# A change to a kernel

A Trainium2 kernel in raw Bass for eight cores. Each change is traced through the code before it is run; then its result is given, and at the end why.

## The inputs

From the reference program:

~~~python
D_MODEL = 1024
BATCH = 16
SEQ = 2048
DEPTH = 2
HEAD_DIM = 64
ROPE_THETA = 10000.0
BLOCK = 128
NORM_EPS = 1e-6
NEG_INF = -1e30
DA_HEADS = D_MODEL // (2 * HEAD_DIM)
DA_QK = DA_HEADS * 2 * HEAD_DIM
DA_V = DA_HEADS * 2 * HEAD_DIM
WINDOW = 128
SW_HEADS = D_MODEL // HEAD_DIM
SW_KV_HEADS = 4
SW_GROUP = SW_HEADS // SW_KV_HEADS
FFN_HIDDEN = ((8 * D_MODEL // 3 + 255) // 256) * 256
N_A = DEPTH // 2
N_B = DEPTH - N_A
def setup_inputs(seed: int = 0) -> dict:
    key = jax.random.key(seed)
    ks = jax.random.split(key, 24)
    f32 = jnp.float32
    def w(k, shape, fan_in):
        return jax.random.normal(k, shape, f32) * (fan_in ** -0.5)
    def gain(k, shape):
        return 1.0 + 0.02 * jax.random.normal(k, shape, f32)
    x = jax.random.normal(ks[0], (BATCH, SEQ, D_MODEL), f32)
    offset = jax.random.randint(ks[1], (BATCH, 1), 0, 4096, dtype=jnp.int32)
    positions = jnp.arange(SEQ, dtype=jnp.int32)[None, :] + offset
    return {
        'x': x,
        'positions': positions,
        'attn_norm': gain(ks[2], (DEPTH, D_MODEL)),
        'ffn_norm': gain(ks[3], (DEPTH, D_MODEL)),
        'w_gate_up': w(ks[4], (DEPTH, D_MODEL, 2 * FFN_HIDDEN), D_MODEL),
        'w_down': w(ks[5], (DEPTH, FFN_HIDDEN, D_MODEL), FFN_HIDDEN),
        'da_w_qkv': w(ks[6], (N_A, D_MODEL, 2 * DA_QK + DA_V), D_MODEL),
        'da_q_norm': gain(ks[7], (N_A, 2, HEAD_DIM)),
        'da_k_norm': gain(ks[8], (N_A, 2, HEAD_DIM)),
        'da_lambda': 0.1 * jax.random.normal(ks[9], (N_A, 4, HEAD_DIM), f32),
        'da_subln': gain(ks[10], (N_A, 2 * HEAD_DIM)),
        'da_w_o': w(ks[11], (N_A, DA_V, D_MODEL), DA_V),
        'kv_norm': gain(ks[12], (D_MODEL,)),
        'w_kv': w(ks[13], (D_MODEL, 2 * SW_KV_HEADS * HEAD_DIM), D_MODEL),
        'k_norm': gain(ks[14], (HEAD_DIM,)),
        'sw_w_q': w(ks[15], (N_B, D_MODEL, SW_HEADS * HEAD_DIM), D_MODEL),
        'sw_q_norm': gain(ks[16], (N_B, HEAD_DIM)),
        'sw_sinks': 0.5 * jax.random.normal(ks[17], (N_B, SW_HEADS), f32),
        'sw_w_o': w(ks[18], (N_B, SW_HEADS * HEAD_DIM, D_MODEL), SW_HEADS * HEAD_DIM),
    }
~~~

## The kernel

This version passes the check below. Parts that the changes do not touch are left out, as marked.

~~~python
import math
from contextlib import ExitStack
import numpy as np
import concourse.bass as bass
import concourse.mybir as mybir
from concourse.bass_utils import run_bass_kernel_spmd
F32 = mybir.dt.float32
BF16 = mybir.dt.bfloat16
I32 = mybir.dt.int32
ALU = mybir.AluOpType
AF = mybir.ActivationFunctionType
AX = mybir.AxisListType
D = 1024
S_LEN = 2048
NSEQ = 2
T = 512
NST = 4
NMT = S_LEN // T
NT = NSEQ * NMT
HID = 2816
NHC = 22
NDN = 11
EPS = 1e-6
NRING = 5
NX = 12
NSTG = 4
LAMBDA_INIT = 0.8 - 0.6 * math.exp(-0.3 * 0)
P_AN0, P_AN1, P_FN0, P_FN1, P_KVN = 0, 8, 16, 24, 32
P_QN0, P_KN0, P_SUB, P_KN1, P_QN1 = 40, 41, 42, 43, 44
P_SINK = 45
P_LAM = 61
P_INVF = 61 + 256
NPC = P_INVF + 1
C_ID, C_MCUR, C_MPREV, C_BONES, C_OMEAN, C_RPERM = 0, 128, 256, 384, 512, 640
NCC = 768
SLABS = ["qk%d" % n for n in range(8)] + ["v0_%d_%d" % (hf, q) for hf in range(2) for q in range(2)]
SLABS += ["wo0_%d" % n for n in range(4)] + ["gu0_%d" % i for i in range(NHC)] + ["dn0_%d" % k for k in range(NDN)]
SLABS += ["k1"] + ["q1_%d" % n for n in range(4)] + ["v1"] + ["wo1_%d" % n for n in range(4)]
SLABS += ["gu1_%d" % i for i in range(NHC)] + ["dn1_%d" % k for k in range(NDN)]
NSLAB = len(SLABS)
SLAB_ID = {s: i for i, s in enumerate(SLABS)}
def layers(s):
    return s < NT, s >= 1
def job_order(s):
    l0, l1 = layers(s)
    a = [(0, j) for j in range(16 if s == 0 else 8)] if l0 else []
    b = [(1, j) for j in range(10)] if l1 else []
    if l0 and l1:
        out = a[:5] + b[:5] + a[5:6] + b[5:8] + a[6:7] + b[8:] + a[7:]
    else:
        out = a + b
    return out, [(2, j) for j in range(8, 16)] if s + 1 < NT else []
NZ = [len(job_order(s)[0]) for s in range(NT + 1)]
JOBS = [job_order(s)[0] + job_order(s)[1] for s in range(NT + 1)]
JB = [sum(len(j) for j in JOBS[:s]) for s in range(NT + 2)]
def job_tile(s, k):
    return s + (0, -1, 1)[JOBS[s][k][0]]
def raw_banks():
    bank, before, held = [], [], {}
    for s in range(NT + 1):
        for k in range(len(JOBS[s])):
            n = JB[s] + k
            b = (0, 1, 4, 2)[k % 4] if k < NZ[s] else n % 2
            bank.append(b)
            before.append(held.get(b))
            held[b] = n
    return bank, before
RAW, RAW_BEFORE = raw_banks()
STAT = (2, 1, 7, 7)
def n_values(s):
    l0, l1 = layers(s)
    return (4 if l1 else 0) + (8 if l0 else 0)
VB = [sum(n_values(q) for q in range(s)) for s in range(NT + 2)]
def swa_units(mt):
    units = []
    for st in range(NST):
        blks = [(st * 128, st, C_MPREV)] if 4 * mt + st > 0 else []
        blks.append((128 + st * 128, st + 1, C_MCUR))
        for g in range(2):
            for bi, blk in enumerate(blks):
                units.append((st, g, bi == 0, bi == len(blks) - 1) + blk)
    return units
def att_steps(u):
    return [(h, j) for h in range(8) for j in range(4 * (u % NMT) + 4)]
def prob_bases():
    bw, ba, n = [], [], 0
    for s in range(NT + 1):
        l0, l1 = layers(s)
        bw.append(n)
        n += len(swa_units((s - 1) % NMT)) if l1 else 0
        ba.append(n)
        n += len(att_steps(s)) if l0 else 0
    return bw, ba
PBW, PBA = prob_bases()
def norm_order():
    order = [(0, 0)]
    for s in range(NT + 1):
        l0, l1 = layers(s)
        order += [(3, s - 1)] if l1 else []
        if l0:
            order += [(1, s)] + ([(0, s + 1)] if s + 1 < NT else []) + [(2, s)]
    return {k: i for i, k in enumerate(order)}
def mask_counts():
    out, n = [], 0
    for s in range(NT + 1):
        l0, l1 = layers(s)
        for _ in swa_units((s - 1) % NMT) if l1 else []:
            n += 1
            out.append((n, True))
        for h, j in att_steps(s) if l0 else []:
            diag = j >= 4 * (s % NMT)
            n += int(diag)
            out.append((n, diag))
    return out
def front_steps(s):
    return {NMT - 1: 47}.get(s % NMT, 18) if all(layers(s)) else 0
def score_banks():
    banks, free, held = [], [], {}
    for s in range(NT + 1):
        l0, l1 = layers(s)
        pairs = [(5, 6)] * len(swa_units((s - 1) % NMT)) if l1 else []
        if l0:
            n = front_steps(s)
            pairs += [(5, 6)] * n + [((5, 6), (7, 5), (6, 7))[k % 3] for k in range(len(att_steps(s)) - n)]
        for p in pairs:
            banks.append(p)
            free.append(tuple(held.get(b, 0) for b in p))
            for half, b in enumerate(p):
                held[b] = 2 * len(banks) - 1 + half
    return banks, free
SBANK, SFREE = score_banks()
MASKED = mask_counts()
NORD = norm_order()
COST = {"raw": 0.87, "bon": 0.22, "rot": 0.22, "sS": 0.22, "sAV": 0.48, "S": 0.22, "AV": 0.48, "t1": 0.35, "t0": 0.35, "ss": 0.22,
        "wo1": 0.87, "g1": 0.87, "u1": 0.87, "wo0": 1.73, "dn1": 2.4, "dn0": 2.4, "nm": 0.7, "g0": 1.73, "u0": 1.73}
def cost(it):
    if it[0] == "gap":
        return it[1]
    if it[0] == "vv":
        return 0.87
    return COST.get(it[0], 0.0)
def weave(a, b):
    ta, tb = sum(map(cost, a)) or 1.0, sum(map(cost, b)) or 1.0
    out, i, j, ca, cb = [], 0, 0, 0.0, 0.0
    while i < len(a) or j < len(b):
        if j == len(b) or (i < len(a) and ca / ta <= cb / tb):
            ca += cost(a[i])
            out.append(a[i])
            i += 1
        else:
            cb += cost(b[j])
            out.append(b[j])
            j += 1
    return [it for it in out if it[0] != "gap"]
def norm_items(k, done_with_sums):
    return done_with_sums + [("rst", k)] + [("nm", k, c) for c in range(8)]
def late_values(s):
    return [("vv", 1, v, hf) for v in (6, 7) for hf in range(2)] if all(layers(s)) else []
def z_items(s):
    l0, l1 = layers(s)
    n = NZ[s]
    vals = ([("vv", 0, st, 0) for st in range(NST)] if l1 else []) + ([("vv", 1, v, hf) for v in range(8) for hf in range(2)] if l0 else [])
    out = []
    chunks = [("nm", 2, c) for c in range(8)]
    if l1 and not l0:
        out += [("ss", 2, 7), ("rst", 2)] + chunks
    for k in range(n + 3):
        if k < n:
            out += [("raw", k, 0), ("raw", k, 1)]
        if 0 <= k - 1 < n:
            out.append(("bon", k - 1))
        if l0 and l1:
            if k == 0:
                out += [("ss", 2, 7), ("rst", 2)]
            if 1 <= k < 4:
                out += chunks[3 * k - 3:3 * k]
        if k >= n and vals:
            out.append(vals.pop(0))
        if 0 <= k - 3 < n:
            out.append(("rot", k - 3))
        if k >= n and vals:
            out.append(vals.pop(0))
    late = len(late_values(s))
    out, vals = out + vals[:3], vals[3:len(vals) - late]
    units = []
    if l1:
        nu = len(swa_units((s - 1) % NMT))
        for k in range(nu + 2):
            if k < nu:
                units.append(("sS", k, 0))
            if 0 <= k - 1 < nu:
                units.append(("smk", k - 1))
            if k >= 2:
                units.append(("sAV", k - 2))
            if k < nu:
                units.append(("sS", k, 1))
    return out + weave(units, vals) + ([("halo",)] if l1 else [])
def x_items(s):
    l0, l1 = layers(s)
    att, dense, up = [], [], []
    if l0:
        steps = att_steps(s)
        for k in range(len(steps) + 2):
            whole = k >= front_steps(s)
            if k < len(steps):
                att += [("S", k, 0), ("S", k, 1)] if whole else [("S", k, 0)]
            if 0 <= k - 1 < len(steps) and steps[k - 1][1] >= 4 * (s % NMT):
                att.append(("mk", k - 1))
            if k >= 2:
                h, j = steps[k - 2]
                if j == 0 and h > 0:
                    att.append(("gap", 0.8))
                att.append(("AV", k - 2))
                if j == 1 and h % 2 == 0 and h > 0:
                    att.append(("tail", h // 2 - 1))
            if k < len(steps) and not whole:
                att.append(("S", k, 1))
            if k < 2:
                att += late_values(s)[2 * k:2 * k + 2]
    if l1:
        dense += [("gap", 1.0)] + [("t1", st) for st in range(NST)] + [("gap", 2.0)]
        for o in range(8):
            dense.append(("wo1", o, 0))
            if o > 0:
                dense.append(("ss", 3, o - 1))
            dense += [("wo1", o, 1), ("sq", 3, o)]
        dense += norm_items(3, [("gap", 2.5), ("ss", 3, 7), ("gap", 2.0)])
        for i in range(NHC):
            up += [("g1", i, 0), ("g1", i, 1), ("u1", i, 0), ("u1", i, 1)]
    m = 1 + max((att.index(it) for it in late_values(s)), default=-1)
    n = att.index(("S", front_steps(s), 0)) if att else 0
    return att[:m] + weave(att[m:n], dense) + weave(att[n:], up)
def y_items(s):
    l0, l1 = layers(s)
    nxt = s + 1 < NT
    a, b = [], []
    if l1:
        for o in range(8):
            b += [("dn1", o, 0), ("dn1", o, 1), ("xo", o)]
            if o < 4 and l0:
                b.append(("xr", 4 + o))
    if l0:
        if not l1:
            a += [("xr", 4 + o) for o in range(4)]
        a += [("gap", 6.0), ("tail", 3), ("gap", 5.0)] + [("t0", st) for st in range(NST)] + [("gap", 4.0)]
        for o in range(8):
            a.append(("wo0", o))
            if o > 0:
                a.append(("ss", 1, o - 1))
            a.append(("sq", 1, o))
        a += [("gap", 1.0)] + norm_items(1, [("ss", 1, 7)]) + [("gap", 2.0)]
        if nxt:
            a[a.index(("t0", 3)) + 1:a.index(("t0", 3)) + 1] = [("pos",)] + [("xs", c) for c in range(4)]
    out = weave(a, b)
    if not l0:
        return out
    early = []
    for i in range(NHC):
        early.append(("g0", i))
        if nxt:
# ... lines 261 to 267 left out
        if nxt:
            if 2 <= i < 6:
                early += [("ss", 0, 2 * (i - 2)), ("ss", 0, 2 * (i - 2) + 1)]
            if i == 5:
                early.append(("rst", 0))
            if 6 <= i < 10:
                early += [("nm", 0, 2 * (i - 6)), ("nm", 0, 2 * (i - 6) + 1)]
# ... lines 275 to 278 left out
    for o in range(8):
        late += [("dn0", o, 0), ("dn0", o, 1)]
        if o > 0:
            late.append(("ss", 2, o - 1))
        late.append(("sq", 2, o))
    keys = []
    for k in range(NZ[s], len(JOBS[s]), 2):
        keys += [("raw", k, 0), ("raw", k, 1), ("gap", 2.5), ("bon", k), ("raw", k + 1, 0), ("raw", k + 1, 1), ("gap", 2.5), ("bon", k + 1)]
        keys += [("gap", 4.5), ("rot", k), ("gap", 4.5), ("rot", k + 1), ("gap", 4.5)]
    return out + weave(keys, late)
PROLOGUE = [("xl", c) for c in range(4)] + [("xs", c) for c in range(4)] + [("pos",)] + [("tab", k) for k in range(18)]
for _c in range(8):
    PROLOGUE += [("sq", 0, _c), ("ss", 0, _c)]
PROLOGUE += [("cast", 0), ("cast", 1), ("rst", 0)] + [("nm", 0, c) for c in range(8)] + [("cast", n) for n in range(2, NRING)]
ITEMS = [z_items(s) + x_items(s) + y_items(s) for s in range(NT + 1)]
def item_slabs(s, it):
    kind = it[0]
# ... lines 296 to 302 left out
    if kind in ("wo0", "wo1"):
        return [(s, "%s_%d" % (kind, it[1] // 2))]
    if kind in ("g0", "u0", "g1", "u1"):
        return [(s, "gu%s_%d" % (kind[1], it[1]))]
    if kind in ("dn0", "dn1"):
# ... lines 308 to 310 left out
def load_order():
    order = []
    for s in range(NT + 1):
        for it in ITEMS[s]:
            order += [k for k in item_slabs(s, it) if k not in order[-400:]]
    return order
LOADS = load_order()
LOAD_ID = {k: n for n, k in enumerate(LOADS)}
CASTS = [name for s, name in LOADS if s == (0 if name in SLABS[:SLAB_ID["k1"]] else 1)]
CAST_ID = {name: m for m, name in enumerate(CASTS)}
FIRST_L1 = SLAB_ID["k1"]
def is_cast(n):
    s, name = LOADS[n]
    return s == (0 if SLAB_ID[name] < FIRST_L1 else 1)
# ... lines 325 to 327 left out
        for i, it in enumerate(ITEMS[s]):
# ... lines 329 to 338 left out
CAST_AT = cast_places()
SLAB_GAIN = {"k1": P_KVN, "v1": P_KVN}
SLAB_GAIN.update(("q1_%d" % n, P_AN1) for n in range(4))
def build_program():
# ... lines 343 to 345 left out
    dr["x"] = nc.dram_tensor("x", [NT, 128, 8, T], F32, kind="ExternalInput").ap()
    dr["pos"] = nc.dram_tensor("pos", [NSEQ, S_LEN], I32, kind="ExternalInput").ap()
    dr["w"] = nc.dram_tensor("w", [NSLAB, 128, 2048], F32, kind="ExternalInput").ap()
    dr["params"] = nc.dram_tensor("params", [128, NPC], F32, kind="ExternalInput").ap()
    dr["consts"] = nc.dram_tensor("consts", [128, NCC], F32, kind="ExternalInput").ap()
    out_d = nc.dram_tensor("out", [NT, 128, 8, T], F32, kind="ExternalOutput").ap()
    wscr = nc.dram_tensor("wscr", [NSLAB, 128, 2048], BF16).ap()
    def sb(name, shape, dt):
        return es.enter_context(nc.sbuf_tensor(name, shape, dt))
    def sem(name):
        return es.enter_context(nc.semaphore(name))
# ... lines 357 to 359 left out
    hA = sb("hA", [128, 8, T], BF16)
# ... lines 361 to 363 left out
    hid = sb("hid", [128, NHC, T], BF16)
# ... lines 365 to 367 left out
    PT = [sb("PT%d" % i, [128, 1024], BF16) for i in range(3)]
# ... lines 369 to 372 left out
    gate = [sb("gate%d" % i, [128, T], F32) for i in range(2)]
# ... lines 374 to 393 left out
    ps = es.enter_context(nc.psum_tensor("ps", [128, 8 * 512], F32))
# ... lines 395 to 414 left out
    a_v, a_p, a_oln, a_ors, a_par, a_cw = sem("a_v"), sem("a_p"), sem("a_oln"), sem("a_ors"), sem("a_par"), sem("a_cw")
    a_tr = [sem("a_tr0"), sem("a_tr1")]
    a_sg = [sem("a_sg0"), sem("a_sg1")]
# ... lines 418 to 422 left out
    d_sg1, d_cw, d_mask = sem("d_sg1"), sem("d_cw"), sem("d_mask")
    d_hid = [sem("d_hid0"), sem("d_hid1")]
    g_init, g_t1, g_rope, g_halo = sem("g_init"), sem("g_t1"), sem("g_rope"), sem("g_halo")
    def bank(b, c0=0, n=512):
        return ps[:, b * 512 + c0: b * 512 + c0 + n]
    def cc(off, n=128):
        return cbf[:, off:off + n]
    def slab_view(n, stride):
        return ring[n % NRING][:].rearrange("p (kc n) -> p kc n", n=stride)
    def xc(t, c):
        return xb[:, (8 * t + c) % NX, :]
    def x_loads(t, c):
        return sum(1 for q in range(t + 1) for k in range(8) if (8 * q + k) % NX == (8 * t + c) % NX)
    def x_ready(t, c):
        return x_in[(8 * t + c) % NX], 16 * x_loads(t, c)
    def x_free(t, c):
        n = x_loads(t, c) - 1
        return (x_out[(8 * t + c) % NX], 16 * n) if n else None
# ... lines 441 to 450 left out
        l1 = s >= 1
# ... lines 452 to 473 left out
    def rot_bank(s, k):
        return 5 + (JB[s] + k) % 2 if k < NZ[s] else 2
    def rope_done(n):
        return (d_rope, (n + 1) // 2), (g_rope, n // 2)
    def rot_free(n):
        return (d_rope, (n + 1) // 2) if n % 2 else (d_t2, n)
    def rope_row(s, k):
        l, j = JOBS[s][k]
        if l == 1:
            return K1T[:, j, 128:640] if j < 2 else q1T[:, j - 2, :]
        tok0 = (job_tile(s, k) % NMT) * T
        return hC[:, j, :] if j < 8 else KT0[:, j - 8, tok0:tok0 + T]
    def halo_count(t):
        return 2 * (t - t // NMT)
    def pe_program(pe):
        arrived = set()
        def weights(s, name):
            n = LOAD_ID[(s, name)]
            if n not in arrived:
                arrived.add(n)
                if is_cast(n):
                    pe.wait_ge(a_cw, CAST_ID[name] + 1)
                    pe.wait_ge(d_cw, CAST_ID[name] + 1)
                else:
                    pe.wait_ge(ring_in[n % NRING], in_value[n])
            return n
        def project(s, name, colo, act, b, kcs=range(8), h_in=None):
            sv = slab_view(weights(s, name), 256)
            for kc in kcs:
                if h_in:
                    pe.wait_ge(h_in[0], h_in[1] + kc + 1)
                mm = pe.matmul(bank(b), lhsT=sv[:, kc, colo:colo + 128], rhs=act[:, kc, :], start=(kc == 0), stop=(kc == 7))
            return mm
        def stats(t, k, c):
            n = 8 * NORD[(k, t)] + c
            pe.wait_ge(a_sq, n + 1)
            pe.matmul(bank(STAT[k]), lhsT=cc(C_OMEAN), rhs=sqn[n % 2][:], start=(c == 0), stop=(c == 7)).then_inc(p_ss, 1)
        def raw(s, k, half):
            n = JB[s] + k
            l, j = JOBS[s][k]
            b = RAW[n]
            if half == 0:
                if RAW_BEFORE[n] is not None:
                    pe.wait_ge(d_qn, RAW_BEFORE[n] + 1)
                if k < 4 and s > 0:
                    if b == 4:
                        pe.wait_ge(d_res[0], 16 * s - 1)
                    elif b == 2:
                        pe.wait_ge(*rot_free(JB[s]))
                if k == NZ[s] and s > 0:
                    pe.wait_ge(d_res[1], 16 * s)
                if l != 1 and (k == 0 or k == NZ[s]):
                    pe.wait_ge(d_h[0], 8 * (job_tile(s, k) + 1))
            kcs = range(4 * half, 4 * half + 4)
            if l != 1:
                mm = project(s + l // 2, "qk%d" % (j // 2), (j % 2) * 128, hA, b, kcs)
            elif j < 2:
                mm = project(s, "k1", j * 128, hB, b, kcs, h_in=(d_h[2], 8 * (s - 1)) if j == 0 else None)
            else:
                mm = project(s, "q1_%d" % ((j - 2) // 2), (j % 2) * 128, hB, b, kcs)
            if half:
                mm.then_inc(p_raw, 1)
        def bones(s, k):
            n = JB[s] + k
            pe.wait_ge(a_qsq, n + 1)
            if n >= 1:
                pe.wait_ge(a_qln, n)
            pe.matmul(bank(3), lhsT=cc(C_BONES), rhs=sqj[n % 2][:], start=True, stop=True).then_inc(p_bon, 1)
        def rotate(s, k):
            n = JB[s] + k
            pe.wait_ge(d_qn, n + 1)
            b = rot_bank(s, k)
            if k >= NZ[s]:
                if n >= 1:
                    pe.wait_ge(*rot_free(n))
            elif n >= 2:
                pe.wait_ge(*rot_free(n - 1))
                if k < 2 and b == 5 and s > 0:
                    pe.wait_ge(d_res[0], 16 * s)
            pe.matmul(bank(b), lhsT=cc(C_RPERM), rhs=qnb[n % 3][:], start=True, stop=True).then_inc(p_rot, 1)
        def values(s, l0, i, half):
            v = i + (4 if l0 and s >= 1 else 0)
            b = (7, 0, 1)[v % 3]
            if half == 0:
                if v >= 3:
                    pe.wait_ge(a_v, VB[s] + v - 2)
                elif v > 0:
                    last = max(n for n in range(JB[s], JB[s] + NZ[s]) if RAW[n] == b)
                    pe.wait_ge(d_qn, last + 1)
            if l0:
                sv = slab_view(weights(s, "v0_%d_%d" % (i // 4, half)), 512)
                st = i % 4
                for kc in range(4):
                    mm = pe.matmul(bank(b), lhsT=hA[:, 4 * half + kc, st * 128:(st + 1) * 128], rhs=sv[:, kc, :],
                                   start=(half == 0 and kc == 0), stop=(half == 1 and kc == 3))
                if half:
                    mm.then_inc(p_v, 1)
            else:
                sv = slab_view(weights(s, "v1"), 256)
                for kc in range(8):
                    mm = pe.matmul(bank(b, 0, 256), lhsT=hB[:, kc, i * 128:(i + 1) * 128], rhs=sv[:, kc, 0:256],
                                   start=(kc == 0), stop=(kc == 7))
                mm.then_inc(p_v, 1)
        def window_scores(s, ui, half):
            step = PBW[s] + ui
            st, g, first, last, kc0, vblk, moff = swa_units((s - 1) % NMT)[ui]
            if ui == 0 and half == 0:
                for w in rope_done(JB[s] + max(JOBS[s].index((1, j)) for j in range(10)) + 1):
                    pe.wait_ge(*w)
                for n in (JB[s] + NZ[s] - 1, JB[s] + NZ[s]):
                    pe.wait_ge(*rot_free(n))
                if (s - 1) % NMT > 0:
                    pe.wait_ge(g_halo, halo_count(s - 1))
            if SFREE[step][half]:
                pe.wait_ge(a_p, SFREE[step][half])
            p0 = 64 * half
            pe.matmul(bank(SBANK[step][half]).rearrange("p (a b) -> p a b", a=4), lhsT=K1T[p0:p0 + 64, g, kc0:kc0 + 128],
                      rhs=q1T[p0:p0 + 64, 4 * g:4 * g + 4, st * 128:(st + 1) * 128], start=True, stop=True,
                      tile_position=(p0, 0)).then_inc(p_sc, 1)
        def window_values(s, ui):
            step = PBW[s] + ui
            st, g, first, last, kc0, vblk, moff = swa_units((s - 1) % NMT)[ui]
            pt = PT[step % 3]
            pe.wait_ge(d_mask, MASKED[step][0])
            if ui == 0:
                pe.wait_ge(a_v, VB[s] + 4)
                pe.wait_ge(d_qn, JB[s] + NZ[s])
            for half in range(2):
                for i in range(4):
                    hd = 4 * (2 * g + half) + i
                    b, q = divmod(hd, 6)
                    if first and q == 0 and 4 * (s - 1) + st > 0:
                        pe.wait_ge(d_ob1, 3 * (4 * (s - 1) + st - 1) + b + 1)
                    p0 = half * 512 + i * 128
                    mm = pe.matmul(bank(2 + b, q * 68, 65), lhsT=pt[:, p0:p0 + 128], rhs=V1[:, vblk, 2 * g + half, 0:65],
                                   start=first and q == 0, stop=last, skip_group_check=True)
            mm.then_inc(p_av, 1)
        def scores(u, k, half):
            mt = u % NMT
            h, j = att_steps(u)[k]
            step = PBA[u] + k
            st0 = max(0, j - 4 * mt)
            N = (NST - st0) * 128
            if k == 0 and half == 0:
                for w in rope_done(JB[u] + NZ[u]):
                    pe.wait_ge(*w)
            if SFREE[step][half]:
                pe.wait_ge(a_p, SFREE[step][half])
            if k == front_steps(u) + 1 and half == 0:
                pe.wait_ge(a_v, VB[u + 1])
                if u > 0:
                    pe.wait_ge(d_h[3], 8 * u)
            p0 = 64 * half
            pe.matmul(bank(SBANK[step][half], 0, N), lhsT=KT0[p0:p0 + 64, h, j * 128:(j + 1) * 128], rhs=hC[p0:p0 + 64, h, st0 * 128:T],
                      start=True, stop=True, tile_position=(p0, 0)).then_inc(p_sc, 1)
        def attend(u, k):
            mt = u % NMT
            h, j = att_steps(u)[k]
            step = PBA[u] + k
            st0 = max(0, j - 4 * mt)
            pt = PT[step % 3]
            if MASKED[step][1]:
                pe.wait_ge(d_mask, MASKED[step][0])
            elif k + 2 >= len(att_steps(u)):
                pe.wait_ge(a_p, 2 * step + 2)
            if k == 0:
                pe.wait_ge(a_v, VB[u + 1] - len(late_values(u)) // 2)
            if (h, j) == (4, 0):
                pe.wait_ge(a_v, VB[u + 1])
# ... lines 643 to 647 left out
            for b in range(3):
# ... lines 649 to 651 left out
                for st, c in groups:
                    p0 = c * 512 + (st - st0) * 128
                    q = st if b < 2 else c
                    mm = pe.matmul(bank(2 + b, q * 129, 129), lhsT=pt[:, p0:p0 + 128], rhs=V0[:, j, h, 0:129],
                                   start=(j == 0 and q == 0), stop=(j == 4 * mt + st), skip_group_check=True)
            mm.then_inc(p_av, 1)
        def transposes(t, l, st):
            if l == 0:
# ... lines 660 to 669 left out
            for c in range(8):
                mm = pe.transpose(out=pb[:, c * 128:(c + 1) * 128], in_=ob[:, st, c * 128:(c + 1) * 128], identity=cc(C_ID))
            mm.then_inc(p_tr[l], 1)
        def out_proj(s, l, o, kcs):
            t = s - l
            if o == 0 and kcs[0] == 0:
                pe.wait_ge(a_tr[l], 4 * t + 4)
            if o >= 2 and kcs[0] == 0:
                pe.wait_ge(d_res[l], 16 * t + o - 1)
            mm = project(s, "wo%d_%d" % (l, o // 2), (o % 2) * 128, hB, (2 if l == 0 else 0) + o % 2, kcs)
            if kcs[-1] == 7:
                mm.then_inc(p_wo[l], 1)
        def gate_up0(u, i, up):
            n = NHC * u + i
            if i >= 2:
                if up:
                    pe.wait_ge(d_hid[0], n - 1)
                else:
                    pe.wait_ge(a_sg[0], n - 1)
            elif up and i == 1 and u > 0:
                pe.wait_ge(d_res[1], 16 * u)
            mm = project(u, "gu0_%d" % i, 128 * up, hC, 4 + 2 * (i % 2) + up, h_in=(d_h[1], 8 * u) if i == 0 and not up else None)
            mm.then_inc(p_u[0] if up else p_g[0], 1)
        def gate_up1(s, i, up, half):
            t = s - 1
            q = 2 * i + up
            if half == 0 and i > 0:
                pe.wait_ge(d_hid[1] if up else d_sg1, NHC * t + i)
            mm = project(s, "gu1_%d" % i, 128 * up, hA, up, range(4 * half, 4 * half + 4),
                         h_in=(d_h[3], 8 * t) if q == 0 else None)
            if half:
                mm.then_inc(p_u[1] if up else p_g[1], 1)
        def down(s, l, o, half):
            t = s - l
            if half == 0:
                if o == 0 and l == 1 and t + 1 < NT:
                    pe.wait_ge(a_p, 2 * PBW[s + 1])
                if o == 0:
                    pe.wait_ge(d_hid[l], NHC * t + NHC - 1)
                elif o == 1:
                    pe.wait_ge(d_hid[l], NHC * t + NHC)
                else:
                    pe.wait_ge(d_res[l], 16 * t + 8 + o - 1)
            for kc in range(11 * half, 11 * half + 11):
                k, i = divmod(o * NHC + kc, 16)
                if o == 0 and kc == NHC - 1:
                    pe.wait_ge(d_hid[l], NHC * t + NHC)
                n = weights(s, "dn%d_%d" % (l, k))
                mm = pe.matmul(bank((4 + o % 2, (7, 0)[o % 2])[l]), lhsT=slab_view(n, 128)[:, i, :], rhs=hid[:, kc, :],
                               start=(kc == 0), stop=(kc == NHC - 1))
                if i == 15 and k < NDN - 1:
                    mm.then_inc(p_dsl[l], 1)
            if half:
                mm.then_inc(p_dn[l], 1)
        def do(s, it):
            kind = it[0]
            if kind == "raw":
                raw(s, it[1], it[2])
            elif kind == "bon":
                bones(s, it[1])
            elif kind == "rot":
                rotate(s, it[1])
            elif kind == "vv":
                values(s, it[1], it[2], it[3])
            elif kind == "sS":
                window_scores(s, it[1], it[2])
            elif kind == "sAV":
                window_values(s, it[1])
            elif kind == "S":
                scores(s, it[1], it[2])
            elif kind == "AV":
                attend(s, it[1])
            elif kind == "t1":
                transposes(s - 1, 1, it[1])
            elif kind == "t0":
                transposes(s, 0, it[1])
            elif kind == "wo1":
                out_proj(s, 1, it[1], range(4 * it[2], 4 * it[2] + 4))
            elif kind == "wo0":
                out_proj(s, 0, it[1], range(8))
            elif kind == "g0" or kind == "u0":
                gate_up0(s, it[1], int(kind == "u0"))
            elif kind == "g1" or kind == "u1":
                gate_up1(s, it[1], int(kind == "u1"), it[2])
            elif kind == "dn0":
                down(s, 0, it[1], it[2])
            elif kind == "dn1":
                down(s, 1, it[1], it[2])
        pe.wait_ge(cbf_in, 16)
        pe.wait_ge(g_init, 4)
        for it in PROLOGUE:
            if it[0] == "ss":
                stats(0, 0, it[2])
        for s in range(NT + 1):
            zs = len(z_items(s))
            for n, it in enumerate(ITEMS[s]):
                if it[0] == "ss":
                    k = it[1]
                    t = {0: s + 1, 1: s, 2: s - 1 if n < zs else s, 3: s - 1}[k]
# ... lines 769 to 771 left out
    def act_program(act):
        def square(t, k, c):
# ... lines 774 to 785 left out
            if n >= 2:
                act.wait_ge(p_ss, n - 1)
            act.activation(out=sqn[n % 2][:], in_=src, func=AF.Square).then_inc(a_sq, 1)
        def recip_root(t, k):
            m = NORD[(k, t)]
            act.wait_ge(p_ss, 8 * m + 8)
            if m > 0:
                act.wait_ge(a_rst, m)
            act.activation(out=rn[:], in_=bank(STAT[k]), func=AF.Ln, bias=epsb[:, 0:1], scale=1.0).then_inc(a_ln, 1)
            act.wait_ge(a_ln, m + 1)
            act.activation(out=bank(STAT[k]), in_=rn[:], func=AF.Exp, scale=-0.5).then_inc(a_rst, 1)
        def job_square(n):
            act.wait_ge(p_raw, n + 1)
            act.activation(out=sqj[n % 2][:], in_=bank(RAW[n]), func=AF.Square).then_inc(a_qsq, 1)
        def job_root(n):
            r = rj[n % 2]
            act.wait_ge(p_bon, n + 1)
            if n >= 2:
                act.wait_ge(d_qn, n - 1)
            act.activation(out=r[:], in_=bank(3), func=AF.Ln, bias=epsb[:, 0:1], scale=1.0).then_inc(a_qln, 1)
            act.wait_ge(a_qln, n + 1)
            act.activation(out=r[:], in_=r[:], func=AF.Exp, scale=-0.5).then_inc(a_qrs, 1)
        def values(s, l0, i):
            v = i + (4 if l0 and s >= 1 else 0)
            b = (7, 0, 1)[v % 3]
            act.wait_ge(p_v, VB[s] + v + 1)
            if l0:
                j, hf = 4 * (s % NMT) + i % 4, i // 4
                act.activation(out=V0[:, j, 4 * hf:4 * hf + 4, 0:128], in_=bank(b).rearrange("p (h e) -> p h e", h=4), func=AF.Copy).then_inc(a_v, 1)
            else:
                if i == 0 and (s - 1) % NMT > 0:
                    act.wait_ge(g_halo, halo_count(s - 1))
                act.activation(out=V1[:, 1 + i, :, 0:64], in_=bank(b, 0, 256).rearrange("p (g d) -> p g d", g=4), func=AF.Copy).then_inc(a_v, 1)
        def probs(step, half, N):
            act.wait_ge(p_sc, 2 * step + half + 1)
            if step >= 3 and half == 0:
                act.wait_ge(p_av, step - 2)
            act.activation(out=PT[step % 3][:, 512 * half:512 * half + N], in_=bank(SBANK[step][half], 0, N), func=AF.Exp, scale=0.125).then_inc(a_p, 1)
        def tail(u, k):
            n = 4 * u + k
            r = ssq[n % 2]
            act.wait_ge(d_ssq, 2 * n + 2)
            act.activation(out=r[:], in_=r[:], func=AF.Ln, bias=eps128[:, 0:1], scale=1.0).then_inc(a_oln, 1)
            act.wait_ge(a_oln, n + 1)
            act.activation(out=r[:], in_=r[:], func=AF.Exp, scale=-0.5).then_inc(a_ors, 1)
        def transposed(t, l, st):
            act.wait_ge(p_tr[l], 4 * t + st + 1)
            dst = hB[:, :, st * 128:(st + 1) * 128]
            src = bank((5 if l == 0 else 0) + st % 2).bitcast(BF16).rearrange("p (c t) -> p c t", c=8)
            if l == 0:
                act.activation(out=dst, in_=src, func=AF.Copy, scale=subg[:, 0:1]).then_inc(a_tr[0], 1)
            else:
                act.activation(out=dst, in_=src, func=AF.Copy).then_inc(a_tr[1], 1)
        def gate0(u, i):
            n = NHC * u + i
            act.wait_ge(p_g[0], n + 1)
            if i >= 2:
                act.wait_ge(d_hid[0], n - 1)
            act.activation(out=sgb[:, i % 2, :], in_=bank(4 + 2 * (i % 2)), func=AF.Silu).then_inc(a_sg[0], 1)
        def gate1(t, i):
            n = NHC * t + i
            act.wait_ge(p_g[1], n + 1)
            if i >= 2:
                act.wait_ge(d_hid[1], n - 1)
            act.activation(out=gate[i % 2][:], in_=bank(0), func=AF.Tanh, scale=0.5).then_inc(a_sg[1], 1)
        def table(t, k):
            if k == 9 or k == 17:
                act.wait_ge(d_tab, 18 * t + k + 1)
                dst = sinT if k == 9 else cosT
                act.activation(out=dst[t % 2][:], in_=t2[0][:], func=AF.Sin, scale=float(2 * np.pi)).then_inc(a_sin, 1)
        def cast(n):
            m, name = CAST_ID[LOADS[n][1]], LOADS[n][1]
            act.wait_ge(w_in[m % NSTG], 16 * (m // NSTG + 1))
            if n >= NRING:
                act.wait_ge(*freed(n - NRING))
                if is_cast(n - NRING):
                    act.wait_ge(ring_out[n % NRING], out_value[n - NRING])
            if name in SLAB_GAIN:
                for kc in range(4):
                    g = SLAB_GAIN[name] + kc
                    last = act.activation(out=ring[n % NRING][:, kc * 256:kc * 256 + 256],
                                          in_=wst[m % NSTG][:, kc // 2, kc % 2 * 256:kc % 2 * 256 + 256], func=AF.Copy, scale=prm[:, g:g + 1])
                last.then_inc(a_cw, 1)
            else:
                act.activation(out=ring[n % NRING][:, 0:1024].rearrange("p (a n) -> p a n", a=2), in_=wst[m % NSTG][:, 0:2, :],
                               func=AF.Copy).then_inc(a_cw, 1)
        act.wait_ge(d_par, 2)
        act.activation(out=lam2[:], in_=lam2[:], func=AF.Exp).then_inc(a_par, 1)
        act.activation(out=esink[:], in_=prm[:, P_SINK:P_SINK + 16], func=AF.Exp).then_inc(a_par, 1)
        act.wait_ge(g_init, 4)
        act.wait_ge(d_par, 5)
        for it in PROLOGUE:
# ... lines 878 to 881 left out
            elif it[0] == "sq":
                square(0, 0, it[2])
            elif it[0] == "rst":
                recip_root(0, 0)
        for s in range(NT + 1):
            zs = len(z_items(s))
            for n, it in enumerate(ITEMS[s]):
                kind = it[0]
                if kind in ("sq", "rst"):
                    t = {0: s + 1, 1: s, 2: s - 1 if n < zs else s, 3: s - 1}[it[1]]
                    if kind == "sq":
                        square(t, it[1], it[2])
                    else:
                        recip_root(t, it[1])
                elif kind == "raw" and it[2] == 1:
                    job_square(JB[s] + it[1])
                elif kind == "bon":
# ... lines 899 to 903 left out
                elif kind == "S":
                    h, j = att_steps(s)[it[1]]
                    probs(PBA[s] + it[1], it[2], (NST - max(0, j - 4 * (s % NMT))) * 128)
                elif kind == "tail":
                    tail(s, it[1])
# ... lines 909 to 920 left out
    def dve_program(dve):
        def table(t, k):
            n = 18 * t
            ta, tb, ti = t1[0], t2[0], t1[1][:].bitcast(I32)
            if k == 0:
                dve.wait_ge(pos_in, 16 * (t + 1))
                dve.tensor_copy(out=ta[:], in_=ti).then_inc(d_tab, 1)
                return
            dve.wait_ge(d_tab, n + k)
            if k == 1:
                dve.tensor_scalar(out=ta[:], in0=ta[:], scalar1=prm[:, P_INVF:P_INVF + 1], scalar2=float(1.0 / (2 * np.pi)),
                                  op0=ALU.mult, op1=ALU.mult).then_inc(d_tab, 1)
                return
            q, i = divmod(k - 2, 8)
            dst = (sinT if q == 0 else cosT)[t % 2]
            if i == 0:
                if q == 1:
                    dve.wait_ge(a_sin, 2 * t + 1)
                dve.tensor_scalar(out=tb[:], in0=ta[:], scalar1=0.25 * q, scalar2=None, op0=ALU.add).then_inc(d_tab, 1)
            elif i == 1:
                dve.tensor_copy(out=ti, in_=tb[:]).then_inc(d_tab, 1)
            elif i == 2:
                dve.tensor_copy(out=dst[:], in_=ti).then_inc(d_tab, 1)
            elif i == 3 or i == 5:
                dve.tensor_tensor(out=tb[:], in0=tb[:], in1=dst[:], op=ALU.subtract).then_inc(d_tab, 1)
            elif i == 4:
                dve.tensor_single_scalar(out=dst[:], in_=tb[:], scalar=0.5, op=ALU.is_gt).then_inc(d_tab, 1)
            elif i == 6:
                dve.tensor_single_scalar(out=dst[:], in_=tb[:], scalar=-0.5, op=ALU.is_lt).then_inc(d_tab, 1)
            else:
                dve.tensor_tensor(out=tb[:], in0=tb[:], in1=dst[:], op=ALU.add).then_inc(d_tab, 1)
        def norm(t, k, c):
            if c == 0:
                dve.wait_ge(a_rst, NORD[(k, t)] + 1)
            dst = {0: hA, 1: hC, 2: hB, 3: hA}[k]
            src = stage[:, c - 4, :] if k == 0 and c >= 4 else xc(t, c)
            if k == 2:
                dve.tensor_tensor(out=dst[:, c, :], in0=src, in1=bank(STAT[k]), op=ALU.mult).then_inc(d_h[k], 1)
                return
            gcol = {0: P_AN0, 1: P_FN0, 3: P_FN1}[k]
            dve.scalar_tensor_tensor(out=dst[:, c, :], in0=src, scalar=prm[:, gcol + c:gcol + c + 1], in1=bank(STAT[k]),
                                     op0=ALU.mult, op1=ALU.mult).then_inc(d_h[k], 1)
        def job_norm(s, k):
            n = JB[s] + k
            l, j = JOBS[s][k]
            gcol = (P_QN0 if j < 8 else P_KN0) if l != 1 else (P_KN1 if j < 2 else P_QN1)
            dve.wait_ge(a_qrs, n + 1)
            if n >= 3:
                dve.wait_ge(p_rot, n - 2)
                dve.wait_ge(g_t1, n - 2)
            dve.scalar_tensor_tensor(out=qnb[n % 3][:], in0=bank(RAW[n]), scalar=prm[:, gcol:gcol + 1], in1=rj[n % 2][:],
                                     op0=ALU.mult, op1=ALU.mult).then_inc(d_qn, 1)
# ... lines 973 to 1000 left out
        def window_values(s, ui):
            st, g, first, last = swa_units((s - 1) % NMT)[ui][:4]
            if last:
                dve.wait_ge(p_av, PBW[s] + ui + 1)
                if g == 0:
                    window_out(s - 1, st, 0)
                else:
                    window_out(s - 1, st, 1)
                    window_out(s - 1, st, 2)
        def mask(step, moff, nq):
            pt = PT[step % 3][:].rearrange("p (c q n) -> p c q n", c=2, n=128)[:, :, 0:nq, :]
            dve.wait_ge(a_p, 2 * step + 2)
            dve.tensor_tensor(out=pt, in0=pt, in1=cc(moff).unsqueeze(1).unsqueeze(1).to_broadcast([128, 2, nq, 128]),
                              op=ALU.mult).then_inc(d_mask, 1)
        psa = ps[:, 2 * 512:4 * 512].rearrange("p (c n) -> p c n", c=2)[:, :, 0:387].rearrange("p c (s e) -> p c s e", e=129)
        psb = bank(4, 0, 258).rearrange("p (c e) -> p c e", e=129)
        def head_out(u, k):
            h, j = att_steps(u)[k]
            if j < 4 * (u % NMT) + 3:
                return
            n = 8 * u + h
# ... lines 1022 to 1045 left out
        def tail(u, k):
            m = 4 * u + k
            dve.wait_ge(a_ors, m + 1)
            if k == 0 and u > 0:
                dve.wait_ge(p_tr[1], 4 * u)
            for i in range(2):
                n = 2 * m + i
                h = 2 * k + i
                dve.tensor_tensor(out=ob[:, :, h * 128:(h + 1) * 128], in0=eo[n % 3],
                                  in1=ssq[m % 2][:, i, :].unsqueeze(2).to_broadcast([128, 4, 128]), op=ALU.mult).then_inc(d_ob, 1)
        def residual(t, l, part, o):
            if l == 0 and part == 0:
                dve.wait_ge(*x_ready(t, o))
            dve.wait_ge((p_dn if part else p_wo)[l], 8 * t + o + 1)
            b = ((2, 0), (4, 7))[part][l] + (o % 2 if l == 0 or part == 0 else -7 * (o % 2))
            dve.tensor_tensor(out=xc(t, o), in0=xc(t, o), in1=bank(b), op=ALU.add).then_inc(d_res[l], 1)
        def gate1(t, i):
            n = NHC * t + i
            dve.wait_ge(a_sg[1], n + 1)
            dve.scalar_tensor_tensor(out=gate[i % 2][:], in0=gate[i % 2][:], scalar=1.0, in1=bank(0),
                                     op0=ALU.add, op1=ALU.mult).then_inc(d_sg1, 1)
        def up1(t, i):
            n = NHC * t + i
            dve.wait_ge(p_u[1], n + 1)
            dve.wait_ge(d_sg1, n + 1)
            dve.scalar_tensor_tensor(out=hid[:, i, :], in0=gate[i % 2][:], scalar=0.5, in1=bank(1),
                                     op0=ALU.mult, op1=ALU.mult).then_inc(d_hid[1], 1)
        def up0(u, i):
            n = NHC * u + i
            dve.wait_ge(p_u[0], n + 1)
            dve.wait_ge(a_sg[0], n + 1)
            dve.tensor_tensor(out=hid[:, i, :], in0=sgb[:, i % 2, :], in1=bank(5 + 2 * (i % 2)), op=ALU.mult).then_inc(d_hid[0], 1)
        def cast(n):
            m, name = CAST_ID[LOADS[n][1]], LOADS[n][1]
            dve.wait_ge(w_in[m % NSTG], 16 * (m // NSTG + 1))
            if n >= NRING:
                dve.wait_ge(*freed(n - NRING))
                if is_cast(n - NRING):
                    dve.wait_ge(ring_out[n % NRING], out_value[n - NRING])
            dst, src = ring[n % NRING][:, 1024:2048], wst[m % NSTG][:, 2:4, :]
            if name in SLAB_GAIN:
                g = SLAB_GAIN[name] + 4
                dve.tensor_tensor(out=dst.rearrange("p (a k n) -> p a k n", a=2, k=2), in0=src.rearrange("p a (k n) -> p a k n", k=2),
                                  in1=prm[:, g:g + 4].rearrange("p (a k) -> p a k", a=2).unsqueeze(3).to_broadcast([128, 2, 2, 256]),
# ... lines 1090 to 1105 left out
        for it in PROLOGUE:
# ... lines 1107 to 1112 left out
        for s in range(NT + 1):
            for n, it in enumerate(ITEMS[s]):
# ... lines 1115 to 1117 left out
                elif kind == "bon":
                    if it[1] in (0, NZ[s]):
                        dve.wait_ge(a_sin, 2 * min(s + (2 if it[1] else 1), NT))
                    job_norm(s, it[1])
# ... lines 1122 to 1125 left out
                elif kind == "smk":
                    mask(PBW[s] + it[1], swa_units((s - 1) % NMT)[it[1]][6], 4)
                elif kind == "mk":
                    mask(PBA[s] + it[1], C_MCUR, 1)
# ... lines 1130 to 1151 left out
    def pool_program(pool):
        def job_cos(s, k):
            n = JB[s] + k
            l, j = JOBS[s][k]
            pool.wait_ge(d_qn, n + 1)
            if n >= 2:
                pool.wait_ge(*((g_rope, n // 2) if n % 2 else (d_rope, n // 2)))
            pool.tensor_tensor(out=t1[n % 2][:], in0=qnb[n % 3][:], in1=cosT[job_tile(s, k) % 2][:], op=ALU.mult).then_inc(g_t1, 1)
        def job_sum(s, k):
            n = JB[s] + k
            if n % 2:
                pool.wait_ge(d_t2, n + 1)
                pool.wait_ge(g_t1, n + 1)
                pool.tensor_tensor(out=rope_row(s, k), in0=t1[1][:], in1=t2[1][:], op=ALU.add).then_inc(g_rope, 1)
        def halo(t):
            if t % NMT < NMT - 1:
                pool.wait_ge(p_av, PBW[t + 1] + len(swa_units(t % NMT)))
                pool.tensor_copy(out=K1T[:, :, 0:128], in_=K1T[:, :, 512:640]).then_inc(g_halo, 1)
                pool.tensor_copy(out=V1[:, 0, :, 0:64], in_=V1[:, 4, :, 0:64]).then_inc(g_halo, 1)
        def x_in_place(t, c):
            if x_free(t, c):
                pool.wait_ge(*x_free(t, c))
            pool.dma_start(out=xc(t, c), in_=dr["x"][t][:, c, :]).then_inc(x_in[(8 * t + c) % NX], 16)
        def x_staged(t, i):
            if t > 0:
                pool.wait_ge(p_tr[0], 4 * t)
            pool.dma_start(out=stage[:, i, :], in_=dr["x"][t][:, 4 + i, :]).then_inc(st_in[i], 16)
        def positions(t):
            if t > 0:
                pool.wait_ge(d_ob, 8 * t)
            q, m = divmod(t, NMT)
            ti = t1[1][:].bitcast(I32)
            pool.dma_start(out=ti, in_=dr["pos"][q:q + 1, m * T:(m + 1) * T].partition_broadcast(128)).then_inc(pos_in, 16)
        def store(t, o):
            pool.wait_ge(d_res[1], 16 * t + 8 + o + 1)
            pool.dma_start(out=out_d[t][:, o, :], in_=xc(t, o)).then_inc(x_out[(8 * t + o) % NX], 16)
# ... lines 1188 to 1192 left out
        for it in PROLOGUE:
# ... lines 1194 to 1231 left out
        def stage_weights(m):
            if m < NSLAB:
                if m >= NSTG:
                    sp.wait_ge(a_cw, m - NSTG + 1)
                    sp.wait_ge(d_cw, m - NSTG + 1)
                sp.dma_start(out=wst[m % NSTG], in_=dr["w"][SLAB_ID[CASTS[m]]].rearrange("p (a n) -> p a n", a=4)).then_inc(w_in[m % NSTG], 16)
# ... lines 1238 to 1267 left out
def host_pack(inputs):
    f = np.float32
    prm = np.zeros((128, NPC), f)
    def pc(v):
        return np.ascontiguousarray(np.asarray(v, f).reshape(8, 128).T)
# ... lines 1273 to 1280 left out
    prm[:, P_KN1] = np.tile(np.asarray(inputs["k_norm"], f), 2)
    prm[:, P_QN1] = np.tile(np.asarray(inputs["sw_q_norm"], f)[0], 2)
# ... lines 1283 to 1285 left out
    prm[:, P_INVF] = np.tile(inv, 4)
# ... lines 1287 to 1293 left out
    R = np.zeros((128, 128), f)
# ... lines 1295 to 1303 left out
    def cols(w):
        n = w.shape[1] // 256
        return w.reshape(8, 128, n, 256).transpose(2, 1, 0, 3).reshape(n, 128, 2048)
# ... lines 1307 to 1322 left out
def pack_x(x):
    return np.ascontiguousarray(x.reshape(NT, T, 8, 128).transpose(0, 3, 2, 1))
def unpack_out(o):
    return o.reshape(NT, 128, 8, T).transpose(0, 3, 2, 1).reshape(NSEQ, S_LEN, D)
_PROG = {}
# ... lines 1328 to 1349 left out
~~~

## The check

Each version is built for the chip and then run in the instruction-level simulator with its race detector on. The run must end, and the outputs must be finite and agree with the reference within bounds. A version can fail by a data race, a semaphore race, a deadlock, NaN or inf, wrong values, a read of memory that it has not written, or a refusal by the build. The simulator fills memory that was never written with NaN and refuses most reads of bytes that still belong to an earlier tile.

## Change 1, to the kernel above

~~~diff
--- before.py
+++ after.py
@@ -60,7 +60,7 @@
     for s in range(NT + 1):
         for k in range(len(JOBS[s])):
             n = JB[s] + k
-            b = (0, 1, 4, 2)[k % 4] if k < NZ[s] else n % 2
+            b = (4, 2, 0, 1)[k % 4] if k < NZ[s] else n % 2
             bank.append(b)
             before.append(held.get(b))
             held[b] = n
@@ -114,6 +114,11 @@
     return out
 def front_steps(s):
     return {NMT - 1: 47}.get(s % NMT, 18) if all(layers(s)) else 0
+def long_att(s):
+    l0, l1 = layers(s)
+    return l0 and (not l1 or s % NMT >= 2)
+def gate_bank(s, i, up):
+    return up if long_att(s) else (0, 1, 7)[(2 * i + up) % 3]
 def score_banks():
     banks, free, held = [], [], {}
     for s in range(NT + 1):
@@ -121,7 +126,7 @@
         pairs = [(5, 6)] * len(swa_units((s - 1) % NMT)) if l1 else []
         if l0:
             n = front_steps(s)
-            pairs += [(5, 6)] * n + [((5, 6), (7, 5), (6, 7))[k % 3] for k in range(len(att_steps(s)) - n)]
+            pairs += [(5, 6)] * n + [((5, 6), (7, 5), (6, 7))[k % 3 if long_att(s) else 0] for k in range(len(att_steps(s)) - n)]
         for p in pairs:
             banks.append(p)
             free.append(tuple(held.get(b, 0) for b in p))
@@ -163,7 +168,7 @@
     out = []
     chunks = [("nm", 2, c) for c in range(8)]
     if l1 and not l0:
-        out += [("ss", 2, 7), ("rst", 2)] + chunks
+        out += [("ss", 2, 7), ("wm", 24, 6), ("rst", 2)] + chunks
     for k in range(n + 3):
         if k < n:
             out += [("raw", k, 0), ("raw", k, 1)]
@@ -201,7 +206,7 @@
     if l0:
         steps = att_steps(s)
         for k in range(len(steps) + 2):
-            whole = k >= front_steps(s)
+            whole = long_att(s) and k >= front_steps(s)
             if k < len(steps):
                 att += [("S", k, 0), ("S", k, 1)] if whole else [("S", k, 0)]
             if 0 <= k - 1 < len(steps) and steps[k - 1][1] >= 4 * (s % NMT):
@@ -215,6 +220,8 @@
                     att.append(("tail", h // 2 - 1))
             if k < len(steps) and not whole:
                 att.append(("S", k, 1))
+            if not l1:
+                att.append(("wm", 2, 0))
             if k < 2:
                 att += late_values(s)[2 * k:2 * k + 2]
     if l1:
@@ -224,7 +231,7 @@
             if o > 0:
                 dense.append(("ss", 3, o - 1))
             dense += [("wo1", o, 1), ("sq", 3, o)]
-        dense += norm_items(3, [("gap", 2.5), ("ss", 3, 7), ("gap", 2.0)])
+        dense += norm_items(3, [("gap", 2.5), ("ss", 3, 7), ("gap", 2.0)] if l0 else [("wm", 6, 6), ("ss", 3, 7), ("wm", 16, 6)])
         for i in range(NHC):
             up += [("g1", i, 0), ("g1", i, 1), ("u1", i, 0), ("u1", i, 1)]
     m = 1 + max((att.index(it) for it in late_values(s)), default=-1)
@@ -619,7 +626,7 @@
                     pe.wait_ge(*w)
             if SFREE[step][half]:
                 pe.wait_ge(a_p, SFREE[step][half])
-            if k == front_steps(u) + 1 and half == 0:
+            if long_att(u) and k == front_steps(u) + 1 and half == 0:
                 pe.wait_ge(a_v, VB[u + 1])
                 if u > 0:
                     pe.wait_ge(d_h[3], 8 * u)
@@ -693,9 +700,15 @@
         def gate_up1(s, i, up, half):
             t = s - 1
             q = 2 * i + up
-            if half == 0 and i > 0:
-                pe.wait_ge(d_hid[1] if up else d_sg1, NHC * t + i)
-            mm = project(s, "gu1_%d" % i, 128 * up, hA, up, range(4 * half, 4 * half + 4),
+            if half == 0 and long_att(s):
+                if i > 0:
+                    pe.wait_ge(d_hid[1] if up else d_sg1, NHC * t + i)
+            elif half == 0 and q >= 3:
+                if (q - 3) % 2:
+                    pe.wait_ge(d_hid[1], NHC * t + (q - 3) // 2 + 1)
+                else:
+                    pe.wait_ge(d_sg1, NHC * t + (q - 3) // 2 + 1)
+            mm = project(s, "gu1_%d" % i, 128 * up, hA, gate_bank(s, i, up), range(4 * half, 4 * half + 4),
                          h_in=(d_h[3], 8 * t) if q == 0 else None)
             if half:
                 mm.then_inc(p_u[1] if up else p_g[1], 1)
@@ -721,9 +734,14 @@
                     mm.then_inc(p_dsl[l], 1)
             if half:
                 mm.then_inc(p_dn[l], 1)
+        def keep_clock(n, b):
+            for _ in range(n):
+                pe.matmul(bank(b), lhsT=cc(C_OMEAN), rhs=cc(0, 512), start=True, stop=True)
         def do(s, it):
             kind = it[0]
-            if kind == "raw":
+            if kind == "wm":
+                keep_clock(it[1], it[2])
+            elif kind == "raw":
                 raw(s, it[1], it[2])
             elif kind == "bon":
                 bones(s, it[1])
@@ -847,7 +865,7 @@
             act.wait_ge(p_g[1], n + 1)
             if i >= 2:
                 act.wait_ge(d_hid[1], n - 1)
-            act.activation(out=gate[i % 2][:], in_=bank(0), func=AF.Tanh, scale=0.5).then_inc(a_sg[1], 1)
+            act.activation(out=gate[i % 2][:], in_=bank(gate_bank(t + 1, i, 0)), func=AF.Tanh, scale=0.5).then_inc(a_sg[1], 1)
         def table(t, k):
             if k == 9 or k == 17:
                 act.wait_ge(d_tab, 18 * t + k + 1)
@@ -1062,13 +1080,13 @@
         def gate1(t, i):
             n = NHC * t + i
             dve.wait_ge(a_sg[1], n + 1)
-            dve.scalar_tensor_tensor(out=gate[i % 2][:], in0=gate[i % 2][:], scalar=1.0, in1=bank(0),
+            dve.scalar_tensor_tensor(out=gate[i % 2][:], in0=gate[i % 2][:], scalar=1.0, in1=bank(gate_bank(t + 1, i, 0)),
                                      op0=ALU.add, op1=ALU.mult).then_inc(d_sg1, 1)
         def up1(t, i):
             n = NHC * t + i
             dve.wait_ge(p_u[1], n + 1)
             dve.wait_ge(d_sg1, n + 1)
-            dve.scalar_tensor_tensor(out=hid[:, i, :], in0=gate[i % 2][:], scalar=0.5, in1=bank(1),
+            dve.scalar_tensor_tensor(out=hid[:, i, :], in0=gate[i % 2][:], scalar=0.5, in1=bank(gate_bank(t + 1, i, 1)),
                                      op0=ALU.mult, op1=ALU.mult).then_inc(d_hid[1], 1)
         def up0(u, i):
             n = NHC * u + i
~~~

### Trace

1. The hunks in order.
 - `raw_banks`: early jobs take banks (4,2,0,1) instead of (0,1,4,2).
 - `long_att`, `gate_bank`: new helpers choosing the banks of layer-1 gate/up.
 - `score_banks`: with `long_att` false, every pair is (5,6).
 - `z_items`: for s=8, 24 `wm` matmuls into bank 6.
 - `x_items`: `whole` needs `long_att`; `("wm", 2, 0)` goes in at each k when layer 1 is off (s=0); at s=8, `wm` in bank 6 around `("ss", 3, 7)`.
 - `scores`: the a_v and d_h[3] waits at `front_steps(u) + 1` are kept only for `long_att`.
 - `gate_up1`: waits on d_sg1/d_hid[1] by q-3 when not long; bank from `gate_bank`.
 - `keep_clock` and its dispatch: PE matmuls with no semaphore.
 - ACT `gate1`, DVE `gate1` and `up1`: read `gate_bank(t + 1, ...)`.

2. Raw banks: are banks 4 and 2 free at k=0 and k=1? For s>0, k=0 waits `d_res[0], 16 * s - 1`, which is the residual of down-projection o=6, the last user of bank 4. It also follows every wo0 residual from bank 2. k=1 waits `rot_free(JB[s])`, the last late rotation in bank 2. At s=0 the prologue statistics sit in bank 2 (`STAT[0]`), and k=0 waits `d_h[0]` ≥ 8, so all eight norm reads are done. Both banks are free.

3. Banks 0 and 1 now come at k=2 and k=3. `RAW_BEFORE` is recomputed from the same table and gives the d_qn wait. Where late jobs exist they waited `d_res[1], 16 * s`. At s=7 there are none, but `gate_up0` with up=1, i=1 waits `d_res[1], 16 * u`, so the layer-1 down-projection in bank 0 has been read before s=8.

4. The values after the jobs: v=1 (bank 0) and v=2 (bank 1) wait on the maximum n with `RAW[n] == b`. With 16 jobs these are k=14 and k=15; with 18, also 14 and 15; with 10, 6 and 7. Each awaited job's `bon` item comes before its consumer, so no cycle arises. Window values start in banks 2-4 after `d_qn, JB[s] + NZ[s]`, which covers job 16 in bank 4 and job 17 in bank 2. At s=0 `scores` waits for all ropes.

5. `long_att`: NT=8. It holds for s=0, 2, 3, 6, 7 and is false for 1, 4, 5, 8. Rotating gate banks apply at 1, 4, 5, 8: q=0 bank 0, q=1 bank 1, q=2 bank 7, q=3 bank 0. q=3 waits d_sg1 ≥ 22t+1, the DVE read of gate 0, which itself follows ACT's Tanh. q=4 waits d_hid[1] ≥ 22t+1, the read of up 0. q=5 waits d_sg1 ≥ 22t+2, gate 1 in bank 7. A middle trip, q=20 (gate 10, bank 7), awaits q=17, up 8: d_hid[1] ≥ 22t+9. The counts match.

6. Does q=2 meet norm 3 still reading bank 7, now that the wait in `scores` is gone? q=0 waits `h_in=(d_h[3], 8 * t)` per kc up to 8t+8, so all eight norm chunks are done before q=2. Scores do not enter bank 7 in these steps.

7. The end of the rotation: q=41 (up 20) is in bank 7, q=42 (gate 21) in bank 0, q=43 (up 21) in bank 1. `down` o=0 writes bank 7 after d_hid[1] ≥ 22t+21, exactly up 20. o=1 writes bank 0 after 22t+22, which follows d_sg1 for gate 21. ACT and DVE readers take the same bank, since t+1 = s.

8. Scores with (5,6) only: `held` rebuilds `SFREE`, so each half waits a_p for the previous reader of its own bank. The item order of halves drives both PE and ACT. s=4 has 32 steps and front 18, so `att.index(("S", 18, 0))` exists.

9. `keep_clock` operands: `cc(0, 512)` lies in the 768 constant columns, lhsT is 128 wide, and the output is one 512-column bank. `cbf_in` is awaited at the start of the PE program. At s=8, bank 6 was last read by the layer-0 gates, and `down` waited d_hid[0] for those. In x, the last `window_values` waits d_mask after the final window probabilities. Bank 6 holds no live data there.

10. `wm` at s=0 writes bank 0. Who used bank 0 last? With s=0, `v = i`, `b = (7, 0, 1)[v % 3]`: v=7 gives 7 % 3 = 1, bank 0. VB[0]=0 and VB[1]=8. Its first half waits `a_v, VB[s] + v - 2` = 5, so only v=4 is known to be read. Its second half increments p_v to 8, and ACT's `values` then copies bank 0 into V0 and raises a_v to 8.

11. What does PE do next? At s=0 the units list is empty, so `weave(units, vals)` ends z with the two halves of v=7, and no halo follows. x begins with k=0: `whole` is true (front 0), giving `("S",0,0)`, `("S",0,1)`. No mask is due at k-1 = -1 and no AV before k=2. Then `if not l1: att.append(("wm", 2, 0))`. The late-values prefix is empty and the weave partner is empty, so the order stands.

12. Is there a wait between v=7 and that `wm` which covers a_v = 8? `scores` at k=0 waits `rope_done(16)`, counts of d_rope and g_rope from jobs already projected; neither follows ACT's copy of v=7. `SFREE` for banks 5 and 6 is 0 at the first step. The wait `a_v, VB[u + 1]` fires at `k == front_steps(u) + 1`, that is k=1, one step too late; `attend` k=0 also has a_v ≥ 8 but comes at k=2. `keep_clock` itself has no wait.

13. So PE's first `wm` matmul into bank 0 is ordered only behind PE's own stream. ACT's read of bank 0 for v=7 begins at p_v = 8 and nothing holds PE until it ends. Only two short score matmuls separate them. The Trainium skill's PSUM page says that a TensorE write and a ScalarE access to one bank and quadrant must be kept apart by semaphores, and that the hardware does not arbitrate.

14. Later `wm` at k≥1 follow a_v ≥ 8 and touch a bank no one reads; the later raw use of bank 0 is PE in program order. The left-out parts of `pe_program` around the item loop and `act_program` show nothing that the verdict needs, since both `values` bodies and `scores` are printed.

15. Weighing: the bank rotation, the score pairs and the bank-6 warmers close. The k=0 warmer at s=0 is unordered with ACT's read of bank 0 on every schedule, and is met early. The forecast is a race report on PSUM bank 0; wrong V0 values would be the secondary effect if the overlap happened unreported.

Verdict before the run: it fails with a data race (chance of passing: 5 in 100).

### Result

The version failed with a data race.

~~~text
PsumBankConflict: PSUM bank conflict (core 0): Activation READ(ps) and the earlier PE WRITE(ps) both use PSUM bank 0, partitions 0-31, and nothing orders them: the earlier instruction is PE instruction #236 and engine Activation is only synchronized with PE instructions through #232.
Prior Instruction I-395 :  PE Matmult out=[dt.float32@ps_set:[[4096, 128], [1, 512]]] in=[dt.bfloat16@cbf_set:[[768, 128], [1, 512]], dt.bfloat16@cbf_set+512:[[768, 128], [1, 128]]] start_tensor_calc=True stop_tensor_calc=True tile_size=(128, 128) tile_position=(0, 0) 
Current Instruction I-26073 : ACT Activation out=[dt.bfloat16@V0_set+3640:[[16640, 128], [130, 4], [1, 128]]] in=[dt.float32@ps_set:[[4096, 128], [1, 512]], 0, 1, 0] func=ActivationFunctionType.Copy  update:S[a_v]++1
~~~

## Trying a fix

Steps 10 to 13 found this. PE's `wm` Matmult, #236, writes bank 0, while Activation has synchronized only through #232. `V0_set+3640` is block 3, head 4: the copy of v=7. A bank-0 warmer needs `a_v` at `VB[1]` = 8 first.

~~~diff
--- before.py
+++ after.py
@@ -741,4 +741,6 @@
             kind = it[0]
             if kind == "wm":
+                if it[2] == 0:
+                    pe.wait_ge(a_v, VB[s + 1])
                 keep_clock(it[1], it[2])
             elif kind == "raw":
~~~

The wait at s=0 holds every bank-0 warmer until `a_v` is 8, so the v=7 copy is ordered first. That copy needs only `p_v` = 8, which PE raises earlier, so no cycle forms; later `a_v` increments need later PE values. Bank-6 warmers keep their existing ordering. The remaining risk is a second conflict from the rotated raw or gate banks, or an effect of the new items on the left-out cast placement. Chance of passing: 85 in 100.

The patched version passed the check.

The pass bears out the missing order. `VB[1]` is 8, so the new wait holds the warmers at k=0 behind ACT's copy and cures the fault. It gives up the overlap of those two warmers with that copy and takes back no part of the change; at k≥1 it repeats a wait already made. No run tested the bank-6 warmers or another hunk alone, and the patched version was not run on a chip.

## Why change 1 failed

The rule is in the message and on the Trainium skill's PSUM page: two engines on one bank and quadrant must be ordered by a semaphore. The chip does not arbitrate; an overlap raises an error and corrupts data, and a warmer that lands first overwrites v=7. Whether they overlap on silicon was not tested. Before change 1 no warmer existed there, and PE's a_v wait at k=1 was enough.

The trace in hindsight. The forecast was right, and by the true cause. Steps 10 to 13 decided it.

One step is false. Step 2: "the last late rotation in bank 2" does not hold at s=8. Stage 7 has no late jobs, so `rot_free(JB[8])` follows job 197 (JB[8] = 24 + 6·26 + 18 = 198), which rotates in bank 5 + 197 % 2 = 6. No fault follows from this.

The patched version's pass agrees with step 14 on the later warmers, and with the steps that close the gate banks, the score pairs and bank 6. The order of dense work around the left-out lines of `transposes` was not traced.

To carry over. When filler matmuls that carry no wait are added to a PSUM bank, find the accesses to that bank by other engines before and after each filler. Check that the writing engine has waited for the earlier ones, by their own count or by one that follows them, and that the later ones wait for the filler or for PE work after it. The filler's first trip needs its own check.
